# A change to a kernel

A Trainium2 kernel in Tile for eight cores. Each change is traced through the code before it is run; then its result is given, and at the end why.

## The inputs

From the reference program:

~~~python
D_MODEL = 1024
BATCH = 1
SEQ = 256
DEPTH = 1
D_CONV = D_MODEL
CONV_W = 3
N_HEADS = 8
HEAD_DIM = 128
D_ATTN = N_HEADS * HEAD_DIM
MOBA_BLOCK = 256
MOBA_TOPK = 3
Q_CHUNK = 64
D_FF = 2816
EPS = 1e-6
D_IN = 3 * D_CONV + 3 * D_ATTN + 2 * D_MODEL
kernel_name = "hybrid_conv_moba_gated_block"
_drawn_inputs = setup_float32
def setup_float32(seed: int = 0) -> dict:
    key = jax.random.key(0)
    ks = jax.random.split(key, 16)
    nrm = lambda k, shape, fan_in: jax.random.normal(k, shape, jnp.float32) * (fan_in ** -0.5)
    return {
        "x": jax.random.normal(ks[0], (BATCH, SEQ, D_MODEL), jnp.float32),
        "norm_mix": 1.0 + 0.02 * jax.random.normal(ks[1], (D_MODEL,), jnp.float32),
        "w_in": nrm(ks[2], (D_MODEL, D_IN), D_MODEL),
        "conv_a_w": nrm(ks[3], (CONV_W, D_CONV), CONV_W),
        "q_norm": 1.0 + 0.02 * jax.random.normal(ks[4], (HEAD_DIM,), jnp.float32),
        "k_norm": 1.0 + 0.02 * jax.random.normal(ks[5], (HEAD_DIM,), jnp.float32),
        "w_out_a": nrm(ks[6], (D_CONV, D_MODEL), D_CONV),
        "w_out_b": nrm(ks[7], (D_ATTN, D_MODEL), D_ATTN),
        "w_o": nrm(ks[8], (D_MODEL, D_MODEL), D_MODEL),
        "norm_ffn": 1.0 + 0.02 * jax.random.normal(ks[9], (D_MODEL,), jnp.float32),
        "w_up": nrm(ks[10], (D_MODEL, 2 * D_FF), D_MODEL),
        "ffn_conv_w": nrm(ks[11], (CONV_W, 2 * D_FF), CONV_W),
        "ffn_conv_b": 0.02 * jax.random.normal(ks[12], (2 * D_FF,), jnp.float32),
        "w_down": nrm(ks[13], (D_FF, D_MODEL), D_FF),
    }
def setup_float32(seed=0):
    import zlib
    import numpy as np
    out = dict(_drawn_inputs(seed))
    spreads = {}
    factors = {'norm_mix': 2.795,
     'q_norm': 8.0,
     'k_norm': 21.909,
     'norm_ffn': 12.246,
     'ffn_conv_b': 12.455}
    for name, (base, spread) in spreads.items():
        noise = np.random.default_rng([zlib.crc32(name.encode()), seed]).standard_normal(out[name].shape)
        drawn = base * np.exp(spread * noise) if base else spread * noise
        out[name] = __import__('jax').numpy.asarray(drawn.astype(out[name].dtype))
    for name, factor in factors.items():
        out[name] = (out[name] * factor).astype(out[name].dtype)
    return out
def setup_inputs():
    return {k: jnp.asarray(v).astype(jnp.bfloat16) for k, v in setup_float32(0).items()}
~~~

## The kernel

This version passes the check below. Lines that stand in the diff are not repeated here, as marked.

~~~python
import concourse.bass as bass
from concourse import mybir
from concourse.libnrt import PhysicalAddress, get_dma_mask_from_physical
BF = mybir.dt.bfloat16
F32 = mybir.dt.float32
ACT = mybir.ActivationFunctionType
ALU = mybir.AluOpType
AX = mybir.AxisListType
ET = mybir.EngineType
ALL = ("core_a", "core_b", "hbm")
GROUPS = [list(range(8))]
FT = [(0, 128), (128, 128), (256, 96)]
EPS = 1e-6
def J(r):
    return (r % 2) * 4 + r // 2
def input_shard_spec():
    half = ("hbm", "core_a", "core_b")
    return {
        "x": (None, None, "hbm"),
        "norm_mix": ("hbm",),
        "w_in": ("hbm", None),
        "conv_a_w": (None, ALL),
        "norm_ffn": (half,),
        "w_out_a": (None, ALL),
        "w_out_b": (None, ALL),
        "w_o": (None, half),
        "w_down": (ALL, None),
    }
def kernel(tc, ins, outs):
    nc = tc.nc
    out = outs[0]
    pe, dve, act, pool, sp = nc.tensor, nc.vector, nc.scalar, nc.gpsimd, nc.sync
# ... lines 33 to 47 stand in the diff
            i = sp.dma_start(out=dst, in_=src)
            if len(big_loads) >= 3:
                tc.add_manual_dep(
                    i.ins, big_loads[-3].ins.name,
                    mybir.DependencyInfo(mybir.DependencyClass.Sync, mybir.DependencyReason.DATA),
                    reason="pace the weight loads",
                )
            big_loads.append(i)
        wseg = {}
        wout = {}
        pair = (pid // 2) * 256
        def load_seg(nm, s):
            wseg[nm] = W.tile([128, 4, 256], BF, name="w_" + nm)
            load(
                wseg[nm][:],
                ins["w_in"][:, bass.ds(pair + s * 1024, 256)].rearrange("(t p) f -> p t f", p=128),
# ... lines 64 to 70 stand in the diff
        load_out("w_out_a")
        load_out("w_o")
        wup = W.tile([128, 8, 2, 352], BF, name="wup")
        for kk in range(2):
            for g in range(2):
                load(
                    wup[:, kk * 4 : kk * 4 + 4, g, :],
                    ins["w_up"][kk * 512 : kk * 512 + 512, bass.ds(pid * 352 + g * 2816, 352)].rearrange(
                        "(t p) f -> p t f", p=128
# ... lines 80 to 97 stand in the diff
        h_a = act.partition_id() % 2
        ident = A.tile([128, 128], BF, name="ident")
        pool.affine_select(
            out=ident[:], in_=ones[:], pattern=[[-1, 128]], compare_op=ALU.is_equal, fill=0.0, base=0,
            channel_multiplier=1,
        )
        mask = A.tile([128, 128], BF, name="mask")
        pool.affine_select(
            out=mask[:], in_=zero[:], pattern=[[-1, 128]], compare_op=ALU.is_ge, fill=-1e30, base=0,
            channel_multiplier=1,
# ... lines 108 to 124 stand in the diff
        sG = [A.tile([1, 8, 128], F32, name=f"sG{t}") for t in range(2)]
        part = [A.tile([128, 8, 128], BF, name=f"part{t}") for t in range(2)]
        slots = [A.tile([128, 8, 128], BF, name=f"slots{t}") for t in range(2)]
        shard = [A.tile([128, 128], BF, name=f"shard{t}") for t in range(2)]
# ... lines 129 to 138 stand in the diff
            def sem():
                nsem[0] += 1
                return cc.sems[nsem[0] - 1]
            def xchg(dst, src, **kw):
                s = sem()
                inc = cc.remote_dma_broadcast_einops(dst, src, remote_sem=s, **kw)
                cc.wait_inc(s, inc, acquire=[dst])
            def swap(nm):
                there, here = sem(), sem()
                for arm in tc.SwitchCoreId([ET.Pool], n=128):
                    to = PhysicalAddress.from_phys(arm.pa.phys ^ 1)
                    engines = get_dma_mask_from_physical(arm.pa.phys, arm.pa.phys ^ 1)
                    cc.remote_dma_fused(
                        [
                            bass.RemoteDMATransfer(
                                dma_engine_mask=engines,
                                srcs=[snd[nm][:]],
                                dsts=[bass.Dst(rcv[nm][:], rid=to.rid, pnc=to.pnc, write_sem=there.sem)],
                                alu_op=bass.HOSTGEN_ALU_COPY,
                            )
                        ],
                        local_sem=here,
                    )
# ... lines 162 to 225 stand in the diff
            eps2 = A.tile([128, 2], F32, name="eps2")
            dve.tensor_scalar(eps2[:], mse[:], EPS, None, ALU.mult)
            msk = A.tile([128, 2], F32, name="msk")
            scr = A.tile([128, 128], BF, name="scr")
            for t in range(2):
                act.activation(scr[:], kf[:, t], ACT.Square, accum_out=msk[:, t : t + 1])
            dve.scalar_tensor_tensor(msk[:], msk[:], 1.0 / 128, eps2[:], ALU.mult, ALU.add)
# ... lines 233 to 262 stand in the diff
            rl = A.tile([128, 2], F32, name="rl")
# ... lines 264 to 280 stand in the diff
                dve.tensor_reduce(nmx[:, t : t + 1], Ss[t][:, :kk], AX.X, ALU.max, negate=True)
                dve.tensor_mul(nmx[:, t : t + 1], nmx[:, t : t + 1], rqs[:, t : t + 1])
                act.activation(
# ... lines 284 to 297 stand in the diff
                dve.tensor_scalar(P[:, t, :kk], P[:, t, :kk], rl[:, t : t + 1], None, ALU.mult)
            pPTs = []
            for t in range(2):
                pPT = PS.tile([128, 2, 128], BF, name="pPT", tag="pt", bufs=2)
# ... lines 302 to 349 stand in the diff
                out=frow[0:3],
                in_=ins["ffn_conv_w"].rearrange("j (g f) -> j g f", g=2)[:, :, bass.ds(pid_p * 352, 352)],
            )
            pool.dma_start(
                out=frow[3:4],
                in_=ins["ffn_conv_b"].rearrange("(o g f) -> o g f", o=1, g=2)[:, :, bass.ds(pid_p * 352, 352)],
            )
            xcol = A.tile([128, 2, 128], BF, name="xcol")
            pool.dma_start(
                out=xcol[:],
                in_=ins["x"][0, :, bass.ds((pid_p // 2) * 128, 128)].rearrange("(t p) f -> p t f", p=128),
            )
            pxr = PS.tile([128, 256], BF, name="pxr", tag="misc")
            for t in range(2):
                pe.transpose(pxr[:, t * 128 : (t + 1) * 128], xcol[:, t, :], ident[:])
            xres = A.tile([128, 256], BF, name="xres")
            act.copy(xres[:], pxr[:])
            xresg = A.tile([128, 256], F32, name="xresg")
            act.mul(xresg[:], pxr[:], pcl[:, 3:4])
            fcolp = PS.tile([128, 2, 3, 4], BF, name="fcolp", tag="pt", bufs=2)
            for g in range(2):
                for i, (o, n_) in enumerate(FT):
                    pe.transpose(fcolp[:n_, g, i, :], frow[:, g, o : o + n_], ident[:4, :4])
            fcol = A.tile([128, 2, 3, 4], F32, name="fcol")
            act.copy(fcol[:, :, 0:2], fcolp[:, :, 0:2])
            act.copy(fcol[:96, :, 2], fcolp[:96, :, 2])
            fdiag = A.tile([128, 2, 3, 3, 128], BF, name="fdiag")
            for i, (o, n_) in enumerate(FT):
                for g in range(2):
                    for j in range(3):
# ... lines 380 to 403 stand in the diff
                rows = slice(t * 128, (t + 1) * 128)
                px = big("px", (128, 128))
                for k in range(8):
                    pe.matmul(px[:], wout["w_o"][:, k], mG[t][:, k], start=(k == 0), stop=(k == 7))
                dve.scalar_tensor_tensor(x1g[:, rows], px[:], gh[:], xresg[:, rows], ALU.mult, ALU.add)
                xchg(xG[t][:], x1g[:, rows], **AG)
                dve.scalar_tensor_tensor(x1T[:, rows], px[:], 0.5, xres[:, rows], ALU.mult, ALU.add)
                dve.tensor_mul(sqx[:, rows], x1T[:, rows], x1T[:, rows])
                psr = PS.tile([1, 128], F32, name="psr", tag="misc")
# ... lines 413 to 419 stand in the diff
            ssx = A.tile([128, 2], F32, name="ssx")
            rsx = A.tile([128, 2], F32, name="rsx")
# ... lines 422 to 435 stand in the diff
                    pe.matmul(pst[:], sG[t][:, r, :], onesf[0:1, 0:1], start=(r == 0), stop=(r == 7))
                dve.tensor_scalar(ssx[:, t : t + 1], pst[:], 1.0 / 1024, EPS, ALU.mult, ALU.add)
                pool.tensor_tensor(rsx[:, t : t + 1], ssx[:, t : t + 1], mhalf[:, 0:1], ALU.pow)
            def stat_b(t):
                RXp = PS.tile([128, 128], F32, name="RXp", tag="misc")
                pe.matmul(RXp[:], rsx[:, t : t + 1].to_broadcast([128, 128]), identf[:], start=True, stop=True)
                act.copy(RX[:, t * 128 : (t + 1) * 128], RXp[:])
            def norm(t, i):
                n_ = FT[i][1]
                for g in range(2):
                    dve.tensor_tensor(
                        un[:n_, g, i, 2 + t * 128 : 130 + t * 128], pus[t][i][:n_, g],
                        RX[:n_, t * 128 : (t + 1) * 128], ALU.mult,
                    )
            def conv(t, i):
                n_ = FT[i][1]
                rows = slice(t * 128, (t + 1) * 128)
                pc = PS.tile([128, 2, 128], F32, name="pc", tag="pt", bufs=2)
                for g in range(2):
                    for j in range(3):
                        pe.matmul(
                            pc[:n_, g], fdiag[:n_, g, i, j, :n_], un[:n_, g, i, t * 128 + j : t * 128 + j + 128],
                            start=(j == 0), stop=(j == 2),
                        )
                act.activation(gs[:n_, t, i], pc[:n_, 0], ACT.Silu, bias=fcol[:n_, 0, i, 3:4])
                dve.scalar_tensor_tensor(
                    h[:n_, i, rows], pc[:n_, 1], fcol[:n_, 1, i, 3:4], gs[:n_, t, i], ALU.add, ALU.mult
                )
            def down(t):
                rows = slice(t * 128, (t + 1) * 128)
                for c in range(2):
                    pd = big("pd")
                    for i, (o, n_) in enumerate(FT):
                        pe.matmul(
                            pd[:], h[:n_, i, rows], wdn[:n_, i, c * 512 : (c + 1) * 512],
                            start=(i == 0), stop=(i == 2),
                        )
                    to = part[t][:].rearrange("p (q h) f -> p q h f", h=2)[:, :, c]
                    pdv = pd[:].rearrange("p (q f) -> p q f", q=4)
                    if c:
                        act.copy(to, pdv)
                    else:
                        dve.tensor_copy(to, pdv)
                xchg(slots[t][:], part[t][:], rearrange="R p S f -> S p R f")
            def gather(t):
                rows = slice(t * 128, (t + 1) * 128)
                pf = PS.tile([128, 128], F32, name="pf", tag="misc")
                pe.matmul(pf[:], x1T[:, rows], ident[:], start=True, stop=False)
                for r in range(8):
                    pe.matmul(pf[:], ident[:], slots[t][:, r], start=False, stop=(r == 7))
# ... lines 486 to 513 stand in the diff
        for t in range(2):
            for g in range(2):
                sp.dma_start(
                    out=out[0, t * 128 : (t + 1) * 128, g * 512 : (g + 1) * 512].rearrange("p (q f) -> p q f", q=4),
                    in_=fin[t][:].rearrange("p (q h) f -> p q h f", h=2)[:, :, g],
                )
~~~

## The check

Each version is built for the chip and then run in the instruction-level simulator with its race detector on. The run must end, and the outputs must be finite and agree with the reference within bounds. A version can fail by a data race, a semaphore race, a deadlock, NaN or inf, wrong values, a read of memory that it has not written, or a refusal by the build. The simulator fills memory that was never written with NaN and refuses most reads of bytes that still belong to an earlier tile. Tile gives a tile its slot at its first write; tiles of one tag take their slots in the order in which the code first writes them, while other ready work may be reordered; a deadlock over slots is found when the kernel is built.

## Change 1, to the kernel above

~~~diff
--- before.py
+++ after.py
@@ -33,15 +33,13 @@
     with tc.sbuf_pool(name="w", bufs=1) as W, tc.sbuf_pool(name="a", bufs=1) as A, tc.psum_pool(
         name="ps", bufs=1
     ) as PS, tc.manual_schedule(engines={ET.PE, ET.SP, ET.Activation, ET.DVE, ET.Pool}):
-        big = lambda nm, shape=(128, 512): PS.tile(list(shape), F32, name=nm, tag="big", bufs=4)
+        big = lambda nm, shape=(128, 512): PS.tile(list(shape), F32, name=nm, tag="big", bufs=6)
         xn = A.tile([128, 2, 512], BF, name="x_nat")
         for t in range(2):
             act.dma_start(out=xn[:, t], in_=ins["x"][0, t * 128 : (t + 1) * 128, :])
         grow = A.tile([4, 128], BF, name="grow")
         pool.dma_start(out=grow[:], in_=ins["norm_mix"].rearrange("(t p) -> t p", p=128))
         prow = A.tile([6, 128], BF, name="prow")
-        act.dma_start(out=prow[4:5, :], in_=ins["q_norm"].rearrange("(o p) -> o p", o=1))
-        act.dma_start(out=prow[5:6, :], in_=ins["k_norm"].rearrange("(o p) -> o p", o=1))
         pid = sp.partition_id()
         big_loads = []
         def load(dst, src):
@@ -64,7 +62,11 @@
             )
         def load_out(nm):
             wout[nm] = W.tile([128, 8, 128], BF, name=nm)
-            load(wout[nm][:], ins[nm].rearrange("(t p) f -> p t f", p=128))
+            for kk in range(2):
+                load(
+                    wout[nm][:, kk * 4 : kk * 4 + 4],
+                    ins[nm][kk * 512 : kk * 512 + 512, :].rearrange("(t p) f -> p t f", p=128),
+                )
         for nm, s in (("k", 4), ("q", 3), ("v", 5), ("cg", 1), ("xa", 2), ("bg", 0), ("ga", 6), ("gb", 7)):
             load_seg(nm, s)
         load_out("w_out_b")
@@ -80,18 +82,16 @@
                     ),
                 )
         wdn = W.tile([128, 3, 1024], BF, name="wdn")
-        load(wdn[:, 0:2, :], ins["w_down"][0:256, :].rearrange("(t p) f -> p t f", p=128))
-        load(wdn[:96, 2, :], ins["w_down"][256:352, :])
+        for i, (o, n_) in enumerate(FT):
+            load(wdn[:n_, i, :], ins["w_down"][o : o + n_, :])
         ones = A.tile([128, 128], BF, name="ones")
         dve.memset(ones[:], 1.0)
+        zero = A.tile([128, 128], BF, name="zero")
+        dve.memset(zero[:], 0.0)
+        mhalf = A.tile([128, 2], F32, name="mhalf")
+        dve.memset(mhalf[:], -0.5)
         onesf = A.tile([128, 128], F32, name="onesf")
         dve.memset(onesf[:], 1.0)
-        wu = A.tile([128, 512], BF, name="wu")
-        dve.memset(wu[:], 0.5)
-        mhalf = A.tile([128, 2], F32, name="mhalf")
-        dve.memset(mhalf[:], -0.5)
-        zero = A.tile([128, 128], BF, name="zero")
-        dve.memset(zero[:], 0.0)
         tab = A.tile([128, 1], F32, name="tab")
         act.activation(tab[:], ones[:, 0:1], ACT.Exp)
         h_d = dve.partition_id() % 2
@@ -108,17 +108,23 @@
         )
         pool.dma_start(out=prow[0:3, :], in_=ins["conv_a_w"][:, :])
         pool.dma_start(out=prow[3:4, :], in_=ins["norm_ffn"].rearrange("(o p) -> o p", o=1))
+        pool.dma_start(out=prow[4:5, :], in_=ins["q_norm"].rearrange("(o p) -> o p", o=1))
+        pool.dma_start(out=prow[5:6, :], in_=ins["k_norm"].rearrange("(o p) -> o p", o=1))
         identf = A.tile([128, 128], F32, name="identf")
+        pool.affine_select(
+            out=identf[:], in_=onesf[:], pattern=[[-1, 128]], compare_op=ALU.is_equal, fill=0.0, base=0,
+            channel_multiplier=1,
+        )
         def warm(n):
-            pw = PS.tile([128, 512], F32, name="pw", tag="pw")
+            pw = PS.tile([128, 128], F32, name="pw", tag="pw")
             for _ in range(n):
-                pe.matmul(pw[:], wu[:, 0:128], wu[:], start=True, stop=True)
+                pe.matmul(pw[:], ones[:], ones[:], start=True, stop=True)
         SEGS = ("k", "q", "v", "cg", "xa", "bg", "ga", "gb")
         snd = {nm: A.tile([128, 256], BF, name="snd_" + nm) for nm in SEGS}
         rcv = {nm: A.tile([128, 256], BF, name="rcv_" + nm) for nm in SEGS}
         snd["ss"] = A.tile([128, 2], F32, name="snd_ss")
         rcv["ss"] = A.tile([128, 2], F32, name="rcv_ss")
-        yaG = A.tile([128, 8, 256], BF, name="yaG")
+        yaG = [A.tile([128, 8, 128], BF, name=f"yaG{t}") for t in range(2)]
         oG = [A.tile([128, 8, 128], BF, name=f"oG{t}") for t in range(2)]
         mG = [A.tile([128, 8, 128], BF, name=f"mG{t}") for t in range(2)]
         xG = [A.tile([128, 8, 128], BF, name=f"xG{t}") for t in range(2)]
@@ -129,10 +135,9 @@
         fin = [A.tile([128, 8, 128], BF, name=f"fin{t}") for t in range(2)]
         with tc.collective(
             replica_groups=GROUPS,
-            shared_outs=[yaG[:]]
-            + [r_[:] for r_ in rcv.values()]
-            + [t_[:] for l_ in (oG, mG, xG, sG, slots, fin) for t_ in l_],
-            sems=31,
+            shared_outs=[r_[:] for r_ in rcv.values()]
+            + [t_[:] for l_ in (oG, yaG, mG, xG, sG, slots, fin) for t_ in l_],
+            sems=32,
         ) as cc:
             nsem = [0]
             local = []
@@ -162,64 +167,67 @@
                 cc.wait_inc(there, 16, acquire=[rcv[nm][:]])
                 local.append((here, snd[nm]))
             AG = dict(repeat="R p f -> S p R f")
-            warm(6)
+            warm(22)
             pgc = PS.tile([128, 4], BF, name="pgc", tag="misc")
             xT = A.tile([128, 4, 256], BF, name="xT")
             sq = A.tile([128, 512], BF, name="sq")
             gmix = A.tile([128, 4], F32, name="gmix")
             pe.transpose(pgc[:], grow[:, :], ident[:4, :4])
             dve.tensor_copy(gmix[:], pgc[:])
+            ssv = snd["ss"]
+            for t in range(2):
+                act.activation(sq[:], xn[:, t], ACT.Square, accum_out=ssv[:, t : t + 1])
             for t in range(2):
                 rows = slice(t * 128, (t + 1) * 128)
                 pt = PS.tile([128, 4, 128], BF, name="pt", tag="pt", bufs=2)
                 for k in range(4):
                     pe.transpose(pt[:, k, :], xn[:, t, k * 128 : (k + 1) * 128], ident[:])
+                kd = 2 if t else 4
                 dve.tensor_tensor(
-                    xT[:, 0:2, rows], pt[:, 0:2], gmix[:, 0:2].unsqueeze(2).to_broadcast([128, 2, 128]), ALU.mult
-                )
-                for k in range(2, 4):
+                    xT[:, 0:kd, rows], pt[:, 0:kd], gmix[:, 0:kd].unsqueeze(2).to_broadcast([128, kd, 128]), ALU.mult
+                )
+                for k in range(kd, 4):
                     act.mul(xT[:, k, rows], pt[:, k], gmix[:, k : k + 1])
-            ssv = snd["ss"]
-            for t in range(2):
-                act.activation(sq[:], xn[:, t], ACT.Square, accum_out=ssv[:, t : t + 1])
-            dve.tensor_copy(identf[:], ident[:])
-            prc = PS.tile([128, 6], BF, name="prc", tag="misc")
-            pe.transpose(prc[:], prow[:, :], ident[:6, :6])
-            pcl = A.tile([128, 6], F32, name="pcl")
-            dve.tensor_copy(pcl[:], prc[:])
-            qkg = A.tile([128, 1], F32, name="qkg")
-            dve.tensor_mul(qkg[:], pcl[:, 4:5], pcl[:, 5:6])
-            gh = A.tile([128, 1], F32, name="gh")
-            dve.tensor_scalar(gh[:], pcl[:, 3:4], 0.5, None, ALU.mult)
-            cdiag = A.tile([128, 3, 128], BF, name="cdiag")
-            def nat(nm):
-                p = big("p_" + nm, (128, 2, 256))
+            own, got = {}, {}
+            def nat_mm(nm):
+                own[nm] = p = big("p_" + nm, (128, 2, 256))
                 for t in range(2):
                     for k in range(4):
                         pe.matmul(
                             p[:, t], xT[:, k, t * 128 : (t + 1) * 128], wseg[nm][:, k], start=(k == 0), stop=(k == 3)
                         )
-                act.copy(
-                    snd[nm][:, 0:256].rearrange("p (t f) -> p t f", t=2), p[:, :, bass.ds(h_a * (-128) + 128, 128)]
-                )
-                swap(nm)
-                return p[:, :, bass.ds(h_d * 128, 128)], rcv[nm][:, 0:256].rearrange("p (t f) -> p t f", t=2)
-            def trn(nm):
-                p = big("p_" + nm, (128, 512))
-                for b in range(2):
+            def trn_mm(nm, blocks=(0, 1)):
+                if 0 in blocks:
+                    own[nm] = big("p_" + nm, (128, 512))
+                for b in blocks:
                     for k in range(4):
                         pe.matmul(
-                            p[:, b * 256 : (b + 1) * 256], wseg[nm][:, k, b * 128 : (b + 1) * 128], xT[:, k],
+                            own[nm][:, b * 256 : (b + 1) * 256], wseg[nm][:, k, b * 128 : (b + 1) * 128], xT[:, k],
                             start=(k == 0), stop=(k == 3),
                         )
-                act.copy(snd[nm][:], p[:, bass.ds(h_a * (-256) + 256, 256)])
-                swap(nm)
-                return p[:, bass.ds(h_d * 256, 256)], rcv[nm][:]
-            k_own, k_rcv = nat("k")
+            def send(nm):
+                p = own[nm]
+                if nm in "kv":
+                    act.copy(
+                        snd[nm][:].rearrange("p (t f) -> p t f", t=2), p[:, :, bass.ds(h_a * (-128) + 128, 128)]
+                    )
+                    own[nm] = p[:, :, bass.ds(h_d * 128, 128)]
+                    got[nm] = rcv[nm][:].rearrange("p (t f) -> p t f", t=2)
+                else:
+                    act.copy(snd[nm][:], p[:, bass.ds(h_a * (-256) + 256, 256)])
+                    own[nm] = p[:, bass.ds(h_d * 256, 256)]
+                    got[nm] = rcv[nm][:]
+            nat_mm("k")
+            send("k")
+            swap("k")
             swap("ss")
-            q_own, q_rcv = trn("q")
+            trn_mm("q")
+            send("q")
+            swap("q")
+            nat_mm("v")
+            trn_mm("cg")
             kf = A.tile([128, 2, 128], F32, name="kf")
-            dve.tensor_tensor(kf[:], k_own, k_rcv, ALU.add)
+            dve.tensor_tensor(kf[:], own["k"], got["k"], ALU.add)
             mse = A.tile([128, 2], F32, name="mse")
             dve.tensor_tensor(mse[:], ssv[:], rcv["ss"][:], ALU.add)
             dve.tensor_scalar(mse[:], mse[:], 1.0 / 1024, EPS, ALU.mult, ALU.add)
@@ -233,30 +241,37 @@
             rst = A.tile([128, 2], F32, name="rst")
             rk = A.tile([128, 2], F32, name="rk")
             pool.tensor_tensor(rk[:], msk[:], mhalf[:], ALU.pow)
+            send("v")
+            swap("v")
             qT = A.tile([128, 256], BF, name="qT")
-            dve.tensor_tensor(qT[:], q_own, q_rcv, ALU.add)
-            v_own, v_rcv = nat("v")
-            pool.tensor_tensor(rst[:], mse[:], mhalf[:], ALU.pow)
-            kn = A.tile([128, 2, 128], BF, name="kn")
-            for t in range(2):
-                dve.tensor_scalar(kn[:, t], kf[:, t], rk[:, t : t + 1], None, ALU.mult)
+            dve.tensor_tensor(qT[:], own["q"], got["q"], ALU.add)
+            prc = PS.tile([128, 6], BF, name="prc", tag="misc")
+            pe.transpose(prc[:], prow[:, :], ident[:6, :6])
+            pcl = A.tile([128, 6], F32, name="pcl")
+            dve.tensor_copy(pcl[:], prc[:])
+            qkg = A.tile([128, 1], F32, name="qkg")
+            dve.tensor_mul(qkg[:], pcl[:, 4:5], pcl[:, 5:6])
             sqq = A.tile([128, 256], BF, name="sqq")
             act.activation(sqq[:], qT[:], ACT.Square)
-            cg_own, cg_rcv = trn("cg")
+            send("cg")
             pss = PS.tile([128, 2], F32, name="pss", tag="misc")
             for t in range(2):
                 pe.matmul(pss[:, t : t + 1], sqq[:, t * 128 : (t + 1) * 128], ones[:, 0:1], start=True, stop=True)
-            pkT = PS.tile([128, 256], BF, name="pkT", tag="pt", bufs=2)
-            for t in range(2):
-                pe.transpose(pkT[:, t * 128 : (t + 1) * 128], kn[:, t], ident[:])
+            trn_mm("xa", (0,))
+            kn = A.tile([128, 2, 128], BF, name="kn")
+            for t in range(2):
+                dve.tensor_scalar(kn[:, t], kf[:, t], rk[:, t : t + 1], None, ALU.mult)
             msq = A.tile([128, 2], F32, name="msq")
             dve.scalar_tensor_tensor(msq[:], pss[:], 1.0 / 128, eps2[:], ALU.mult, ALU.add)
             rq = A.tile([128, 2], F32, name="rq")
             pool.tensor_tensor(rq[:], msq[:], mhalf[:], ALU.pow)
+            swap("cg")
+            pool.tensor_tensor(rst[:], mse[:], mhalf[:], ALU.pow)
+            pkT = PS.tile([128, 256], BF, name="pkT", tag="pt", bufs=2)
+            for t in range(2):
+                pe.transpose(pkT[:, t * 128 : (t + 1) * 128], kn[:, t], ident[:])
             kT = A.tile([128, 256], BF, name="kT")
             dve.tensor_scalar(kT[:], pkT[:], qkg[:], None, ALU.mult)
-            vn = A.tile([128, 2, 128], BF, name="vn")
-            dve.tensor_tensor(vn[:], v_own, v_rcv, ALU.add)
             rqs = A.tile([128, 2], F32, name="rqs")
             nmx = A.tile([128, 2], F32, name="nmx")
             l = A.tile([128, 2], F32, name="l")
@@ -264,17 +279,23 @@
             P = A.tile([128, 2, 256], BF, name="P")
             PT = A.tile([128, 3, 128], BF, name="PT")
             oT = A.tile([128, 256], BF, name="oT")
-            xa_own, xa_rcv = trn("xa")
-            Ss = []
+            Ss = [big("S", (128, 256)) for _ in range(2)]
+            for t in range(2):
+                pe.matmul(Ss[t][:, t * 128 : t * 128 + 128], ident[:], mask[:], start=True, stop=False)
             for t in range(2):
                 kk = 128 * (t + 1)
-                S = big("S", (128, 256))
+                S = Ss[t]
                 qs = qT[:, t * 128 : (t + 1) * 128]
-                pe.matmul(S[:, t * 128 : kk], ident[:], mask[:], start=True, stop=False)
                 pe.matmul(S[:, t * 128 : kk], qs, kT[:, t * 128 : kk], start=False, stop=True)
                 if t:
                     pe.matmul(S[:, 0:128], qs, kT[:, 0:128], start=True, stop=True)
-                Ss.append(S)
+            trn_mm("xa", (1,))
+            Rp = PS.tile([128, 256], F32, name="Rp", tag="misc")
+            for t in range(2):
+                pe.matmul(
+                    Rp[:, t * 128 : (t + 1) * 128], rst[:, t : t + 1].to_broadcast([128, 128]), identf[:],
+                    start=True, stop=True,
+                )
             dve.tensor_scalar(rqs[:], rq[:], 128**-0.5, None, ALU.mult)
             for t in range(2):
                 kk = 128 * (t + 1)
@@ -284,14 +305,13 @@
                     P[:, t, :kk], Ss[t][:, :kk], ACT.Exp, bias=nmx[:, t : t + 1], scale=rqs[:, t : t + 1],
                     accum_out=l[:, t : t + 1],
                 )
-            Rp = PS.tile([128, 256], F32, name="Rp", tag="misc")
-            for t in range(2):
-                pe.matmul(
-                    Rp[:, t * 128 : (t + 1) * 128], rst[:, t : t + 1].to_broadcast([128, 128]), identf[:],
-                    start=True, stop=True,
-                )
+            send("xa")
+            swap("xa")
+            trn_mm("bg")
             R = A.tile([128, 256], F32, name="R")
             act.copy(R[:], Rp[:])
+            vn = A.tile([128, 2, 128], BF, name="vn")
+            dve.tensor_tensor(vn[:], own["v"], got["v"], ALU.add)
             for t in range(2):
                 kk = 128 * (t + 1)
                 dve.reciprocal(rl[:, t : t + 1], l[:, t : t + 1])
@@ -302,48 +322,58 @@
                 for j in range(t + 1):
                     pe.transpose(pPT[:, j], P[:, t, j * 128 : (j + 1) * 128], ident[:])
                 pPTs.append(pPT)
-            po = PS.tile([128, 2, 256], F32, name="po", tag="misc")
+            po = PS.tile([128, 2, 128], F32, name="po", tag="misc")
             n = 0
             for t in range(2):
                 for j in range(t + 1):
                     dve.tensor_scalar(PT[:, n + j], pPTs[t][:, j], rst[:, j : j + 1], None, ALU.mult)
                 for j in range(t + 1):
-                    pe.matmul(po[:, t, 0:128], vn[:, j], PT[:, n + j], start=(j == 0), stop=(j == t))
+                    pe.matmul(po[:, t], vn[:, j], PT[:, n + j], start=(j == 0), stop=(j == t))
                 n += t + 1
-                act.copy(oT[:, t * 128 : (t + 1) * 128], po[:, t, 0:128])
+                act.copy(oT[:, t * 128 : (t + 1) * 128], po[:, t])
                 xchg(oG[t][:], oT[:, t * 128 : (t + 1) * 128], **AG)
-            bg_own, bg_rcv = trn("bg")
+            send("bg")
+            swap("bg")
             R2 = A.tile([128, 256], F32, name="R2")
             cgs = A.tile([128, 256], F32, name="cgs")
-            dve.tensor_tensor(cgs[:], cg_own, cg_rcv, ALU.add)
+            dve.tensor_tensor(cgs[:], own["cg"], got["cg"], ALU.add)
             dve.tensor_mul(R2[:], R[:], R[:])
             dve.tensor_mul(cgs[:], cgs[:], R2[:])
             xas = A.tile([128, 256], F32, name="xas")
-            dve.tensor_tensor(xas[:], xa_own, xa_rcv, ALU.add)
+            dve.tensor_tensor(xas[:], own["xa"], got["xa"], ALU.add)
             tcv = A.tile([128, 260], BF, name="tcv")
             dve.memset(tcv[:, 0:2], 0.0)
             dve.tensor_tensor(tcv[:, 2:258], xas[:], cgs[:], ALU.mult)
+            cdiag = A.tile([128, 3, 128], BF, name="cdiag")
             for j in range(3):
-                dve.tensor_scalar(cdiag[:, j], ident[:], pcl[:, j : j + 1], None, ALU.mult)
-            ga_own, ga_rcv = trn("ga")
+                act.mul(cdiag[:, j], ident[:], pcl[:, j : j + 1])
+            trn_mm("ga")
             bgs = A.tile([128, 256], F32, name="bgs")
-            dve.tensor_tensor(bgs[:], bg_own, bg_rcv, ALU.add)
+            dve.tensor_tensor(bgs[:], own["bg"], got["bg"], ALU.add)
             dve.tensor_mul(bgs[:], bgs[:], R[:])
             cvp = big("cvp", (128, 256))
             for j in range(3):
                 pe.matmul(cvp[:], cdiag[:, j], tcv[:, j : j + 256], start=(j == 0), stop=(j == 2))
+            send("ga")
+            swap("ga")
             yaT = A.tile([128, 256], BF, name="yaT")
-            dve.tensor_tensor(yaT[:], cvp[:], bgs[:], ALU.mult)
-            xchg(yaG[:], yaT[:], **AG)
-            gb_own, gb_rcv = trn("gb")
+            for t in range(2):
+                rows = slice(t * 128, (t + 1) * 128)
+                dve.tensor_tensor(yaT[:, rows], cvp[:, rows], bgs[:, rows], ALU.mult)
+                xchg(yaG[t][:], yaT[:, rows], **AG)
+            trn_mm("gb")
+            send("gb")
+            swap("gb")
             th = {}
-            for nm, own, got in (("ga", ga_own, ga_rcv), ("gb", gb_own, gb_rcv)):
+            for nm in ("ga", "gb"):
                 gr = A.tile([128, 256], F32, name="gr_" + nm)
-                dve.tensor_tensor(gr[:], own, got, ALU.add)
+                dve.tensor_tensor(gr[:], own[nm], got[nm], ALU.add)
                 dve.tensor_mul(gr[:], gr[:], R[:])
                 th[nm] = A.tile([128, 256], F32, name="th_" + nm)
                 act.activation(th[nm][:], gr[:], ACT.Tanh, scale=0.5)
             act.activation(tab[:], ones[:, 0:1], ACT.Silu)
+            gh = A.tile([128, 1], F32, name="gh")
+            dve.tensor_scalar(gh[:], pcl[:, 3:4], 0.5, None, ALU.mult)
             pid_p = pool.partition_id()
             frow = A.tile([4, 2, 352], BF, name="frow")
             pool.dma_start(
@@ -380,24 +410,25 @@
                         dve.tensor_scalar(
                             fdiag[:n_, g, i, j, :n_], ident[:n_, :n_], fcol[:n_, g, i, j : j + 1], None, ALU.mult
                         )
-            pa = big("pa", (128, 256))
-            for k in range(8):
-                pe.matmul(pa[:], wout["w_out_a"][:, k], yaG[:, k], start=(k == 0), stop=(k == 7))
             ma = A.tile([128, 256], F32, name="ma")
-            dve.scalar_tensor_tensor(ma[:], th["ga"][:], 1.0, pa[:], ALU.add, ALU.mult)
             mT = A.tile([128, 256], BF, name="mT")
             mb = A.tile([128, 256], F32, name="mb")
             x1T = A.tile([128, 256], BF, name="x1T")
             x1g = A.tile([128, 256], BF, name="x1g")
-            for t in range(2):
-                rows = slice(t * 128, (t + 1) * 128)
-                pb = big("pb", (128, 128))
+            def branch(w, src, dst, gate, t):
+                rows = slice(t * 128, (t + 1) * 128)
+                p = big("p" + w, (128, 128))
                 for k in range(8):
-                    pe.matmul(pb[:], wout["w_out_b"][:, k], oG[t][:, k], start=(k == 0), stop=(k == 7))
-                dve.scalar_tensor_tensor(mb[:, rows], th["gb"][:, rows], 1.0, pb[:], ALU.add, ALU.mult)
+                    pe.matmul(p[:], wout[w][:, k], src[t][:, k], start=(k == 0), stop=(k == 7))
+                dve.scalar_tensor_tensor(dst[:, rows], th[gate][:, rows], 1.0, p[:], ALU.add, ALU.mult)
+            branch("w_out_b", oG, mb, "gb", 0)
+            branch("w_out_b", oG, mb, "gb", 1)
+            for t in range(2):
+                rows = slice(t * 128, (t + 1) * 128)
+                branch("w_out_a", yaG, ma, "ga", t)
                 dve.tensor_tensor(mT[:, rows], mb[:, rows], ma[:, rows], ALU.add)
                 xchg(mG[t][:], mT[:, rows], **AG)
-            warm(4)
+            warm(16)
             sqx = A.tile([128, 256], F32, name="sqx")
             srow = A.tile([1, 256], F32, name="srow")
             for t in range(2):
@@ -413,7 +444,7 @@
                 pe.matmul(psr[:], onesf[:, 0:1], sqx[:, rows], start=True, stop=True)
                 act.copy(srow[:, rows], psr[:])
                 xchg(sG[t][:], srow[:, rows], **AG)
-                warm(3)
+                warm(10)
             un = A.tile([128, 2, 3, 260], BF, name="un")
             dve.memset(un[:, :, :, 0:2], 0.0)
             h = A.tile([128, 3, 256], BF, name="h")
@@ -422,14 +453,16 @@
             RX = A.tile([128, 256], F32, name="RX")
             gs = A.tile([128, 2, 3, 128], F32, name="gs")
             pus = [[None] * 3, [None] * 3]
-            def up(t, i):
-                o, n_ = FT[i]
-                pus[t][i] = big("pu", (128, 2, 128))
-                for g in range(2):
-                    for k in range(8):
-                        pe.matmul(
-                            pus[t][i][:n_, g], wup[:, J(k), g, o : o + n_], xG[t][:, k], start=(k == 0), stop=(k == 7)
-                        )
+            def up(t, kk):
+                for i, (o, n_) in enumerate(FT):
+                    if kk == 0:
+                        pus[t][i] = big("pu", (128, 2, 128))
+                    for g in range(2):
+                        for r in range(kk, 8, 2):
+                            pe.matmul(
+                                pus[t][i][:n_, g], wup[:, J(r), g, o : o + n_], xG[t][:, r],
+                                start=(r == 0), stop=(r == 7),
+                            )
             def stat_a(t):
                 pst = PS.tile([128, 1], F32, name="pst", tag="misc")
                 for r in range(8):
@@ -486,28 +519,23 @@
                 act.copy(shard[t][:], pf[:])
                 xchg(fin[t][:], shard[t][:], **AG)
             up(0, 0)
+            stat_a(0)
+            up(1, 0)
+            stat_b(0)
+            stat_a(1)
             up(0, 1)
-            stat_a(0)
-            up(0, 2)
-            stat_b(0)
+            stat_b(1)
             for i in range(3):
                 norm(0, i)
-            up(1, 0)
-            stat_a(1)
-            conv(0, 0)
             up(1, 1)
-            conv(0, 1)
-            stat_b(1)
-            conv(0, 2)
-            for i in range(2):
+            for i in range(3):
+                conv(0, i)
                 norm(1, i)
-            up(1, 2)
-            norm(1, 2)
-            down(0)
             for i in range(3):
                 conv(1, i)
+            down(0)
+            down(1)
             gather(0)
-            down(1)
             for here, src in local:
                 cc.wait_inc(here, 16, acquire_for_writing=[src[:]], block_collective=True)
             gather(1)
~~~

### Trace

1. Hunks in the diff's order.
 - Tag `big` goes from 4 to 6 slots. The q_norm and k_norm loads move from `act` to `pool`, still into `prow[4:6]`.
 - `load_out` and the `wdn` loads are split. `wu` is gone; `zero` and `mhalf` move earlier; `pw` shrinks to [128,128].
 - `identf` now comes from `pool.affine_select`. `yaG` becomes two tiles; `sems` goes from 31 to 32.
 - `nat`/`trn` become `nat_mm`/`trn_mm`, `send` and `swap`, reordered. `S`, `Rp`, `vn`, `cdiag` and `gh` move; `po` shrinks to [128,2,128].
 - `branch` replaces the pa and pb code; warm counts change.
 - `up(t, i)` becomes `up(t, kk)`, and the tail order changes.

2. Semaphores. Each `swap` takes two: eight segments plus `ss` give 9 × 2 = 18. `xchg` runs for oG, yaG, mG, xG, sG, slots and fin, twice each: 14. The total is 32, equal to `sems=32`. The old count was 18 + 13 = 31. Each call takes a fresh semaphore through `nsem[0] += 1`. Closed.

3. Loads. `wout[nm][:, kk * 4 : kk * 4 + 4]` covers k 0..3 and then 4..7 from rows 0..511 and 512..1023. `wdn` is filled by rows 0..127, 128..255 and 256..351; the last goes to 96 partitions, and `down` reads only `wdn[:n_, i]`. All six rows of `prow` are written by `pool.dma_start` before `pe.transpose(prc[:], prow[:, :], ...)` in program order, and Tile orders the data. Closed.

4. New operands. `identf` reads `onesf`, an SBUF tile set by `dve.memset`; GpSimd touches only SBUF here. `warm` reads `ones`, written before the first warm. `mhalf` and `zero` are memset before use. `act.mul(cdiag[:, j], ident[:], pcl[:, j : j + 1])` has a per-partition scale in SBUF. For t=0, `kd` is 4, so DVE writes all four blocks of `xT` and the ACT loop is empty. For t=1, DVE writes blocks 0 and 1 and ACT writes 2 and 3. Every byte of `xT` has a writer.

5. Do six `big` slots fit in PSUM? In bytes per partition: `big` 6 × 2048 = 12288; `pt` 2 × 1024 = 2048; `misc` 1024 (`po` and `Rp`); `pw` 512. The sum is 15872, under 16384. The shrunken `po` and `pw` are what make room: at their former 2048 each the sum would be 18432. If every slot is rounded to a whole bank, the count is 6 + 2 + 1 + 1 = 10 against 8, and the build refuses. The passing code comes to exactly 8 on that count, yet it also widened `po` to stride 256 while using only `0:128`, which rounding would make pointless. This stays an open risk of refusal.

6. Can the six slots deadlock? First writes in order are k, q, v, cg, xa, S0 | S1, bg, ga, cvp, gb, w_out_b t0 | and so on.
 - S1 reuses k's slot, whose last reader, the `kf` add, is written earlier. bg reuses q's after `qT`; ga, cvp and gb reuse those of v, S0 and S1, after `vn` and the Exps.
 - The branch tiles reuse cg after `cgs` and xa after `xas`, then bg after `bgs` and cvp after `yaT`. The px tiles follow ga and gb, both read by then.
 - `up(0, 0)` and `up(1, 0)` then hold all six. No further `big` tile is written until `down`, which follows all the `norm` calls. No cycle shows here.

7. The `misc` and `pt` chains. `misc` begins pgc, prc, pss, Rp, po. Each reader stands before the next writer: `gmix`, `pcl`, `msq`, then the ACT copy to `R`. `pt` begins pt0, pt1, pkT, pPT0, pPT1; `kT` is read before the pPT transposes. In the tail, pst and RXp alternate with their readers between. Closed.

8. Score accumulation. The mask matmuls now start both tiles first. For t=1, `S[:, 128:256]` starts with the mask, and the q·k matmul with `start=False` adds while its bits are set. Only afterwards does `S[:, 0:128]` start and clear the bank's bits. The finished columns keep their data, because only bits are cleared. S0 and S1 each take a 2048-byte slot of `big`, so neither start reaches the other. Closed.

9. `trn_mm("xa", (0,))` and later `(1,)`: block 0 finishes its four matmuls before block 1 starts in the same bank. The later start clears the bits of a finished group, and its data stay. `own["xa"]` is created once, when 0 is in `blocks`. Closed.

10. `up(t, kk)`. Is each accumulation group finished before another group starts in its bank? `pus[t][i] = big("pu", (128, 2, 128))` takes 1024 bytes of a 2048-byte slot, so g=0 and g=1 lie in one bank. Trace of t=0, i=0:
 - `up(0, 0)`, g=0: r = 0, 2, 4, 6. r=0 has `start=True`; the rest add. Columns 0..127 hold R0+R2+R4+R6, with no stop.
 - `up(0, 0)`, g=1: r=0 has `start=True` again. By the Trainium skill's PSUM page, this clears the written-bits over the whole 2 KiB bank on the quadrants written, not only over its own columns. Columns 0..127 keep their sums but lose their bits. Columns 128..255 then gather r = 0, 2, 4, 6.
 - `up(0, 1)`, g=0: r=1 comes with `start=(r == 0)` false. The bits of columns 0..127 are clear, so the matmul overwrites and sets them. r = 3, 5, 7 add.
 - `up(0, 1)`, g=1: its bits are still set, so r = 1, 3, 5, 7 add correctly.

11. Does anything restore g=0's bits between the two calls? `stat_a`, `up(1, 0)` and `stat_b` write other tiles, and none re-adds r = 0, 2, 4, 6. The final `pus[0][0][:, 0]` is R1+R3+R5+R7, half of the contraction. The same holds for i=1 (128 rows) and i=2 (96 rows, three quadrants, the same for g=0 and g=1), and for t=1. The old loop ran k = 0..7 for g=0 before g=1 started, so its clear came only after completion.

12. Effect. `norm` multiplies the half sum by `RX`; `conv` filters it and takes Silu as the gate of `h`. `down` and `gather` carry it to every output column. All values are written and finite, so no NaN follows. With norm_ffn scaled by 12.246, the FFN branch is not small beside the residual, and dropping half the gate's 1024 inputs is far beyond rounding.

13. Remaining tail. `conv(0, i)` reads `un` columns up to 129, written by `norm(0, i)`. `conv(1, i)` reads 128..257, with `norm(0, i)` and `norm(1, i)` both written before it. `gather` follows both `down` calls and the slots' `xchg` waits. No further fault appears.

14. Weighing. The clear of g=0's bits by g=1's start is certain on every schedule, since TensorE's PSUM writes land in issue order. The bank count of step 5 would be met earlier if slots are rounded, but the byte total fits. The forecast is finite outputs with wrong values from the FFN gate, with a build refusal as the second possibility.

Verdict before the run: it gives wrong values (chance of passing: 3 in 100).

### Result

The version was refused by the build.

~~~text
ValueError: Not enough space for pool "ps" with 20 kb per partition, max_allocated=0 in MemoryType.PSUM. There was 8 banks left
Pool allocated at kernel.py:40
~~~

## Why change 1 failed

Another version passed the same check. Against the failing version:

~~~diff
--- before.py
+++ after.py
@@ -33,7 +33,7 @@
     with tc.sbuf_pool(name="w", bufs=1) as W, tc.sbuf_pool(name="a", bufs=1) as A, tc.psum_pool(
         name="ps", bufs=1
     ) as PS, tc.manual_schedule(engines={ET.PE, ET.SP, ET.Activation, ET.DVE, ET.Pool}):
-        big = lambda nm, shape=(128, 512): PS.tile(list(shape), F32, name=nm, tag="big", bufs=6)
+        big = lambda nm, shape=(128, 512): PS.tile(list(shape), F32, name=nm, tag="big", bufs=5)
         xn = A.tile([128, 2, 512], BF, name="x_nat")
         for t in range(2):
             act.dma_start(out=xn[:, t], in_=ins["x"][0, t * 128 : (t + 1) * 128, :])
@@ -116,7 +116,7 @@
             channel_multiplier=1,
         )
         def warm(n):
-            pw = PS.tile([128, 128], F32, name="pw", tag="pw")
+            pw = PS.tile([128, 128], F32, name="pw", tag="misc")
             for _ in range(n):
                 pe.matmul(pw[:], ones[:], ones[:], start=True, stop=True)
         SEGS = ("k", "q", "v", "cg", "xa", "bg", "ga", "gb")
@@ -453,15 +453,22 @@
             RX = A.tile([128, 256], F32, name="RX")
             gs = A.tile([128, 2, 3, 128], F32, name="gs")
             pus = [[None] * 3, [None] * 3]
+            pus2 = []
             def up(t, kk):
-                for i, (o, n_) in enumerate(FT):
-                    if kk == 0:
+                for i in (2, 0, 1) if t and kk else range(3):
+                    o, n_ = FT[i]
+                    if kk == 0 and i < 2:
                         pus[t][i] = big("pu", (128, 2, 128))
+                    elif kk == 0:
+                        if t == 0:
+                            pus2.append(big("pu2", (128, 2, 2, 128)))
+                        pus[t][i] = pus2[0][:, t]
                     for g in range(2):
                         for r in range(kk, 8, 2):
                             pe.matmul(
                                 pus[t][i][:n_, g], wup[:, J(r), g, o : o + n_], xG[t][:, r],
-                                start=(r == 0), stop=(r == 7),
+                                start=(r == 0 and g == 0 and (i < 2 or t == 0)),
+                                stop=(r == 7 and g == 1 and (i < 2 or t == 1)),
                             )
             def stat_a(t):
                 pst = PS.tile([128, 1], F32, name="pst", tag="misc")
@@ -525,9 +532,10 @@
             stat_a(1)
             up(0, 1)
             stat_b(1)
-            for i in range(3):
-                norm(0, i)
+            norm(0, 0)
+            norm(0, 1)
             up(1, 1)
+            norm(0, 2)
             for i in range(3):
                 conv(0, i)
                 norm(1, i)
~~~

The message is about space in the PSUM pool. Tile pads a PSUM tile to whole banks of 2 KiB, and a tag holds its `bufs` slots. The changed line `tag="big", bufs=6` takes 6 banks, `pt` with `bufs=2` takes 2, `misc` takes 1 and `tag="pw"` takes 1. That is 10 banks, or 20 KiB, which is the 20 kb printed, against the 8 banks left. The version before the change had `bufs=4`, so 4 + 2 + 1 + 1 = 8 fitted exactly. Shrinking `pw` to `(128, 128)` and `po` to half width frees nothing, since each slot still costs a whole bank. The rule rests on Tile's padding; the figures in the message agree with it.

The repair sets `bufs=5` and moves `pw` to `tag="misc"`: 5 + 2 + 1 = 8. That cures the shortage. Five slots also cannot hold the six `pu` tiles that `up(0, 0)` and `up(1, 0)` leave open together, so the repair packs `pus[0][2]` and `pus[1][2]` into one `pu2` tile of 2048 bytes. Five slots without that packing were not run.

The trace in hindsight. Step 5 went wrong. It had the right count, "10 against 8", and let it go because `po` had been widened to stride 256, which "rounding would make pointless". A programmer's wide stride is no evidence about the allocator. The old kernel's 8 banks of 8, and the padding of each PSUM tile to whole banks, were enough to settle it. The claim that the shrunken `po` and `pw` "make room" is false for the same reason, and step 14's "the byte total fits" rests on it.

The written-bits fault of steps 10 and 11 follows from the code and the Trainium skill's PSUM page: `start=(r == 0)` for g=1 clears the bits of the unfinished g=0. It was not run, since no program was built. The passing version does not have it: its `start` also requires `g == 0`, and for the shared `pu2` tile `t == 0`, so each later group in a bank finds clear bits and its first matmul overwrites.

To carry over. When a change alters `bufs` or tags in a PSUM pool, count slots per tag as whole 2 KiB banks and compare with 8; making a tile smaller than a bank saves nothing.
